# A change to a kernel

A Trainium2 kernel in Tile. Each change is traced through the code before it is run; then its result is given, and at the end why.

## The inputs

From the reference program:

~~~python
D_MODEL = 1024
BATCH = 1
SEQ = 512
DEPTH = 2
GRID_W = 64
CTX_LEN = 256
N_MIXERS = 2
N_ATTN_LAYERS = (DEPTH + N_MIXERS - 1) // N_MIXERS
N_RET_LAYERS = DEPTH // N_MIXERS
HEAD_DIM = 64
N_HEADS = D_MODEL // HEAD_DIM
N_KV_HEADS = N_HEADS // 4
GQA_GROUP = N_HEADS // N_KV_HEADS
WINDOW = 128
ATTN_BLOCK = 128
ATTN_PROJ = (N_HEADS + 2 * N_KV_HEADS) * HEAD_DIM
RET_HEADS = D_MODEL // 256
RET_QK_DIM = D_MODEL // RET_HEADS
RET_V_DIM = 2 * D_MODEL // RET_HEADS
RET_VWIDTH = 2 * D_MODEL
RET_CHUNK = 128
RET_PROJ = 2 * D_MODEL + 2 * RET_VWIDTH
D_FF = -(-8 * D_MODEL // (3 * 256)) * 256
ROPE_BASE = 10000.0
EPS = 1e-6
NEG_INF = -1e30
kernel_name = 'hybrid_swa_sink_retention_dit'
_drawn_inputs = setup_inputs
def setup_inputs(seed: int = 0) -> dict:
    key = jax.random.key(seed)
    ks = jax.random.split(key, 19)
    f32 = jnp.float32
    def nrm(k, shape, scale):
        return jax.random.normal(k, shape, f32) * scale
    gamma = 1.0 - 2.0 ** (-5.0 - np.arange(RET_HEADS))
    decay_init = jnp.asarray(np.log(gamma / (1.0 - gamma)), dtype=f32)
    return {
        'x': nrm(ks[0], (BATCH, SEQ, D_MODEL), 1.0),
        'c': nrm(ks[1], (BATCH, D_MODEL), 1.0),
        'ctx': nrm(ks[2], (BATCH, CTX_LEN, D_MODEL), 1.0),
        'c_ctx': nrm(ks[3], (D_MODEL,), 1.0),
        'ada_w': nrm(ks[4], (DEPTH, D_MODEL, 6 * D_MODEL), 0.5 * D_MODEL ** -0.5),
        'ada_b': nrm(ks[5], (DEPTH, 6 * D_MODEL), 0.02),
        'norm1_g': 1.0 + nrm(ks[6], (DEPTH, D_MODEL), 0.02),
        'norm2_g': 1.0 + nrm(ks[7], (DEPTH, D_MODEL), 0.02),
        'ffn_w_in': nrm(ks[8], (DEPTH, D_MODEL, 2 * D_FF), D_MODEL ** -0.5),
        'ffn_w_out': nrm(ks[9], (DEPTH, D_FF, D_MODEL), D_FF ** -0.5),
        'attn_w_qkv': nrm(ks[10], (N_ATTN_LAYERS, D_MODEL, ATTN_PROJ), D_MODEL ** -0.5),
        'attn_q_norm': 1.0 + nrm(ks[11], (N_ATTN_LAYERS, HEAD_DIM), 0.02),
        'attn_k_norm': 1.0 + nrm(ks[12], (N_ATTN_LAYERS, HEAD_DIM), 0.02),
        'attn_sink': nrm(ks[13], (N_ATTN_LAYERS, N_HEADS), 0.5),
        'attn_w_o': nrm(ks[14], (N_ATTN_LAYERS, N_HEADS * HEAD_DIM, D_MODEL), (N_HEADS * HEAD_DIM) ** -0.5),
        'ret_w_qkvg': nrm(ks[15], (N_RET_LAYERS, D_MODEL, RET_PROJ), D_MODEL ** -0.5),
        'ret_decay_logit': decay_init[None, None, :] + nrm(ks[16], (N_RET_LAYERS, 2, RET_HEADS), 0.01),
        'ret_gn_g': 1.0 + nrm(ks[17], (N_RET_LAYERS, RET_VWIDTH), 0.02),
        'ret_w_o': nrm(ks[18], (N_RET_LAYERS, RET_VWIDTH, D_MODEL), RET_VWIDTH ** -0.5),
    }
def setup_inputs(seed=0):
    import zlib
    import numpy as np
    out = dict(_drawn_inputs(seed))
    spreads = {}
    factors = {'norm1_g': 7.681,
     'norm2_g': 6.412,
     'attn_q_norm': 8.0,
     'attn_k_norm': 8.0,
     'attn_sink': 8.0,
     'ret_gn_g': 8.0}
    for name, (base, spread) in spreads.items():
        noise = np.random.default_rng([zlib.crc32(name.encode()), seed]).standard_normal(out[name].shape)
        drawn = base * np.exp(spread * noise) if base else spread * noise
        out[name] = jnp.asarray(drawn.astype(out[name].dtype))
    for name, factor in factors.items():
        out[name] = (out[name] * factor).astype(out[name].dtype)
    return out
~~~

## The kernel

This version passes the check below. Parts that the changes do not touch are left out, as marked.

~~~python
import math
from contextlib import ExitStack
import concourse.bass as bass
import concourse.tile as tile
from concourse import mybir
from concourse._compat import with_exitstack
F32 = mybir.dt.float32
F32R = mybir.dt.float32r
BF16 = mybir.dt.bfloat16
AF = mybir.ActivationFunctionType
ALU = mybir.AluOpType
P = 128
D = 1024
KT = D // P
SX = 512
SC = 256
# ... lines 17 to 27 left out
HALVES = (slice(0, 256), slice(256, 512))
C_ADAB = 0
# ... lines 30 to 42 left out
def dit_kernel(ctx, tc, xT, cT, crow, small, consts, masks, tabs0, tabs1, jtab, adaQ, adaN, adaT, wst, out):
    nc = tc.nc
    mult, add, sub = ALU.mult, ALU.add, ALU.subtract
    PSUM = bass.MemoryType.PSUM
    NTOK = (SX, SC)
    grid = ctx.enter_context(tc.tile_pool(name="grid", bufs=1, side="right"))
    nc.vector.memset(grid.tile([P, 56], F32, name="off_grid"), 0.0)
    cp = ctx.enter_context(tc.tile_pool(name="cp", bufs=1, reuse_waits="tile"))
    rp = ctx.enter_context(tc.tile_pool(name="rp", bufs=1, reuse_waits="tile"))
    psJ = ctx.enter_context(tc.tile_pool(name="psJ", bufs=1, reuse_waits="tile", space=PSUM))
    def T(pool, cols, tag, bufs, dt=F32):
        return pool.tile([P, cols], dt, tag=tag, bufs=bufs, name=tag)
    def pj(n=512):
        return T(psJ, 512, "pj", 2)[:, :n]
# ... lines 57 to 63 left out
    mods = {(l, s): cp.tile([P, 6, 8], F32, name=f"mod{l}{s}") for l in range(2) for s in range(2)}
# ... lines 65 to 75 left out
    def after(ins, others):
        for o in others:
            tc.add_manual_dep(ins.ins, o.ins.name, order, reason="table set turn")
    def ln_exp_turn():
        pre = nc.scalar.preload_act_table_set("natural_log_exp_and_others")
        after(pre, turn["silu"])
        turn.update(pre=pre, lnexp=[], silu=[])
    def lnexp(*args, **kw):
        ins = nc.scalar.activation(*args, **kw)
        after(ins, [turn["pre"]])
        turn["lnexp"].append(ins)
        return ins
    def silu(out_, in_):
        ins = nc.scalar.activation(out_, in_, AF.Silu)
        after(ins, turn["silu"][:1] or turn["lnexp"])
        turn["silu"].append(ins)
    def fold_gain(l, s, which, d0=0, d1=8):
        g0 = (2 * l + which) * 8
        nc.vector.scalar_tensor_tensor(acol[l, s, which][:, d0:d1], mods[l, s][:, 3 * which + 1, d0:d1], 1.0,
                                       gm2[:, g0 + d0:g0 + d1], add, mult)
    wpos, wsel, ring = [0], [0], []
    def w_raw(pool=None, bufs=2):
        raw = T(pool or rp, 1024, "wraw", bufs)
        nc.sync.dma_start(raw, wst[wpos[0]])
# ... lines 100 to 102 left out
        bufs = own
# ... lines 104 to 109 left out
    def next_w(pool, own=2, raw=None, behind=(), late=()):
        raw = raw or w_raw()
        w = w_parts(pool, own)
        after(split(raw, *w, behind), late)
# ... lines 114 to 129 left out
    def split(t, hi, lo, behind=()):
        after(nc.scalar.copy(hi, t), behind)
        return nc.vector.tensor_tensor(lo, t, hi, op=sub)
    def load_stream(s, engines=(nc.sync, nc.sync)):
# ... lines 134 to 142 left out
        else:
            for k in range(0, KT, 2):
                t = T(rp, 512, "res", 12)
                nc.sync.dma_start(t.rearrange("p (a n) -> p a n", a=2), cT[:, k:k + 2, :])
                res += [t[:, 0:SC], t[:, SC:2 * SC]]
# ... lines 148 to 150 left out
    def t_hn(n):
        return T(rp, 512, "hn", 2)[:, :n]
    def t_y(s):
        return T(rp, NTOK[s], f"y{s}", 1)
    def neg_half_rstd(y, z, tot, count, behind=()):
        after(lnexp(y, tot, AF.Ln, scale=1.0 / count, bias=eps), behind)
        lnexp(y, y, AF.Exp, scale=-0.5)
        ins = nc.scalar.activation(z, y, AF.Square, scale=0.5 / math.sqrt(count))
# ... lines 159 to 162 left out
    def add_square(s, k, t, c=slice(None), eng=nc.vector, tmp=t_sq, fresh=True):
# ... lines 164 to 167 left out
        sq = tmp(NTOK[s])[:, c]
# ... lines 169 to 171 left out
    def rms(s, c=slice(None), bank=pj, behind=()):
# ... lines 173 to 175 left out
        after(nc.tensor.matmul(tot, ones, y, start=True, stop=True), behind)
# ... lines 177 to 182 left out
    def h_tiles(s):
        hi = t_h(s)
        if s == 0:
            return hi, t_h(s)
        return hi[:, 0:SC], hi[:, SC:2 * SC]
    def modulate(l, s, which, k, res, h, c=slice(None), t=None, behind=()):
        y = ssq[s][:, c]
        if t is None:
            t = t_hn(y.shape[1])
        after(nc.vector.scalar_tensor_tensor(t, res[k][:, c], acol[l, s, which][:, k:k + 1], y, mult, mult), behind)
        hi, lo = h[0][:, c], h[1][:, c]
        b = mods[l, s][:, 3 * which, k:k + 1]
        nc.scalar.activation(hi, t, AF.Identity, bias=b)
        return nc.vector.scalar_tensor_tensor(lo, t, b, hi, add, sub)
# ... lines 197 to 202 left out
    def gated_add(s, l, part, d, o, res):
        return nc.vector.scalar_tensor_tensor(res[d], o, mods[l, s][:, part, d:d + 1], res[d], mult, add)
# ... lines 205 to 210 left out
    def ada_tile(l, part, d, streams, cr, behind, room):
# ... lines 212 to 214 left out
        for s in streams:
            junk = T(rp, 1024, "y0", 1, BF16) if l else T(room, 1024, "junk", 1, BF16)
            res.append(nc.vector.tensor_tensor_reduce(junk, w, cr[:, s * 1024:(s + 1) * 1024], 1.0,
                                                      sm_t[:, C_ADAB + l * 48 + j:C_ADAB + l * 48 + j + 1], mult, add,
                                                      mods[l, s][:, part, d:d + 1]))
            after(res[-1], behind)
# ... lines 221 to 235 left out
    after(nc.scalar.preload_act_table_set("silu_and_others"), turn["lnexp"])
    def unit_load(u):
        w = []
        for kk in range(4):
            w.append(T(st_p, 1024, "adan", 8))
            nc.sync.dma_start(w[kk], adaN[u, kk])
        return [t[:, a * 512:(a + 1) * 512] for t in w for a in range(2)]
    def ada_unit(u, w, bank=pT, ccol=ccol):
# ... lines 244 to 251 left out
        def finish():
# ... lines 253 to 255 left out
            for s in range(2):
                nc.vector.tensor_tensor(mods[0, s][:, part, d0:d0 + 4], tv[:, s, :],
# ... lines 258 to 265 left out
    def ada_quarter(q, w, fill):
# ... lines 267 to 281 left out
        bias = sm_t[:, C_ADAB:C_ADAB + 16].rearrange("p (f d) -> p f d", f=2)[:, :, 2 * q:2 * q + 2]
        def columns(s):
            col = mods[0, s][:, 0:2, 2 * q:2 * q + 2]
            nc.vector.tensor_tensor(col, tv[:, s, 0], bias, op=add)
# ... lines 286 to 297 left out
    def load_w(pool, tag, bufs):
        raw.append(T(pool, 1024, tag, bufs))
        nc.sync.dma_start(raw[-1], wst[wpos[0]])
# ... lines 301 to 304 left out
    def split_low():
        i = lows.pop(0)
        nc.vector.tensor_tensor(wkv[i][1], raw[i], wkv[i][0], op=sub)
    lows = [0, 1, 2, 3]
# ... lines 309 to 320 left out
    mtmp = [t_hn(min(4, NM - i) * P) for i in range(0, NM, 4)]
# ... lines 322 to 328 left out
    kvx = [pj(), pj()]
# ... lines 330 to 333 left out
    def squares0(s):
        for k in range(KT):
            add_square(s, k, res0[s][k], tmp=(lambda n: T(st_p, 512, "hs", 3)[:, :n], lambda n: T(st_p, SC, "sc", 2)[:, :n])[s])
# ... lines 337 to 341 left out
    def hidden0(s, *ks, between=()):
        y, ts = ssq[s], []
        for k in ks:
# ... lines 345 to 351 left out
            nc.scalar.activation(h[s][k][0], ts[-1], AF.Identity, bias=mods[0, s][:, 0, k:k + 1])
        for b in between:
            b()
        for k, t in zip(ks, ts):
            nc.vector.scalar_tensor_tensor(h[s][k][1], t, mods[0, s][:, 0, k:k + 1], h[s][k][0], add, sub)
    def keys(s, q):
        for j in range(2):
            o = kvx[j] if s == 0 else kvc[:, j * SC:(j + 1) * SC]
# ... lines 360 to 365 left out
    def values(s, q, tiles=None):
        first = None
        for t in tiles or ((0, 1, 2, 3), (4, 5))[s]:
            tok = slice((t - 4 * s) * P, (t - 4 * s) * P + P)
            o = kvv[t // 2][:, t % 2 * 256:t % 2 * 256 + 256]
            for k in (2 * q, 2 * q + 1):
                cs = slice((k % 4) * 256, (k % 4) * 256 + 256)
                (whi, wlo), (hi, lo) = wkv[2 + q // 2], h[s][k]
                for i, (a, b) in enumerate(((hi, whi), (hi, wlo), (lo, whi))):
# ... lines 375 to 378 left out
    with tc.manual_schedule(engines={mybir.EngineType.PE, mybir.EngineType.DVE, mybir.EngineType.Activation}):
        for n in (SX, SX, SX, SX, 256):
# ... lines 381 to 384 left out
        busy(SX)
# ... lines 386 to 431 left out
    kx, kc = {}, {}
# ... lines 433 to 435 left out
    for a, b, o in zip(kn, ksq, (kvx[0], kvc, kvx[1])):
        nc.scalar.activation(b, o, AF.Square)
        nc.scalar.activation(a, o, AF.Identity, scale=qk_gain[:, 1:2])
# ... lines 439 to 450 left out
    def key_parts(e, src, tag="k", bufs=8):
# ... lines 452 to 456 left out
        nc.vector.tensor_tensor(k1[64:128, :], src, hi_same, op=sub)
        nc.vector.tensor_tensor(k2[0:64, :], src, hi_same, op=sub)
        return k1, k2
    q, stats = {}, {}
    def make_q(j, raw=None):
# ... lines 462 to 464 left out
        else:
            rows = [[T(ap, 656, "pr", PRB, F32R)[:, :512] for _ in range(2)] for _ in range(2)]
            for i, (hi, lo) in enumerate(rows):
                split(raw[:, i * 512:(i + 1) * 512], hi, lo)
# ... lines 469 to 471 left out
        def part(s, k0, k1):
            if k0 == 0:
                o[s] = pj(NTOK[s])
            for k in range(k0, k1):
                mm3(o[s], parts_of(k), h[s][k], k == 0, k == KT - 1)
        def shape(s):
            n = NTOK[s]
            sq, qn = t_sq(n), t_hn(n)
            nc.scalar.activation(qn, o[s], AF.Identity, scale=qk_gain[:, 0:1])
# ... lines 481 to 491 left out
            else:
                qa, qb = qa[:, 0:SC], qa[:, SC:2 * SC]
            nc.scalar.copy(qa[0:64, :], qn[0:64, :])
            nc.scalar.copy(qb[64:128, :], qn[64:128, :])
            nc.vector.tensor_tensor(qa[64:128, :], qn[0:64, :], qa[0:64, :], op=sub)
            nc.vector.tensor_tensor(qb[0:64, :], qn[64:128, :], qb[64:128, :], op=sub)
            q[2 * j, s] = qa
            q[2 * j + 1, s] = qb
        def norms():
            tot = pj(12)
# ... lines 502 to 509 left out
            for e in range(2):
                hd = 2 * j + e
                nc.vector.tensor_scalar(ue[:, e], ue[:, e], nsink[:, hd:hd + 1], -4.0 / HD, op0=mult, op1=mult)
                stats[hd] = qs
# ... lines 514 to 524 left out
    with tc.manual_schedule(engines={mybir.EngineType.PE}):
        after(values(0, 2), [last_key])
# ... lines 527 to 535 left out
        for e in range(2):
            k1, k2 = key_parts(e, kn[1], "kc", 4)
            kc[e], kc[2 + e] = ((k1[:, c], k2[:, c]) for c in HALVES)
# ... lines 539 to 544 left out
    vt = []
    for t in range(6):
        v = T(akv, 256, "v", 6)
        nc.scalar.copy(v, kvv[t // 2][:, t % 2 * 256:t % 2 * 256 + 256])
        vt.append(v)
# ... lines 550 to 555 left out
    class Block:
# ... lines 557 to 562 left out
        def score(self, i):
            g, s, b, n = self.g, self.s, self.b, len(self.keys) * P
            hd, nl = 4 * g + i, len(self.lk) * P
# ... lines 566 to 568 left out
            qt = q[hd, s][:, b * P:(b + 1) * P]
            pt = T(ap, 656, "pr", PRB)[:, :n + 1]
            top = stats[hd][:, 1, c + hd % 2:c + hd % 2 + 1]
            nc.gpsimd.tensor_copy(pt[:, n:n + 1], top)
            lo, x0 = st[:, i % 2:i % 2 + 1], self.lk[0] * P if nl else 0
            if nl == 384:
                runs = [(nl, SC, 5 * P, [(0, SC, kc)]), (0, nl, 2 * P, [(0, nl, kx)])]
            elif nl == 0:
                runs = [(0, SC, 5 * P, [(0, SC, kc)])]
            elif b == 0:
                runs = [(0, n, 3 * P, [(0, nl, kx), (nl, SC, kc)])]
            else:
                runs = [(0, n, 0, [(0, SC, kc), (SC, nl, kx)])]
            for c0, w, m0, parts in runs:
                bank = pS()[:, :w]
                for p0, pw, kk in parts:
                    for r in range(2):
                        keys = kk[g][r] if kk is kc else kk[g][r][:, x0:x0 + pw]
                        nc.tensor.matmul(bank[:, p0:p0 + pw], qt, keys, start=r == 0, stop=r == 1)
                nc.vector.tensor_tensor_reduce(pt[:, c0:c0 + w], bank, mask[:, m0:m0 + w], 1.0, top, add, ALU.min, lo)
                top = lo
# ... lines 590 to 592 left out
            y = stats[hd][:, 0, c:c + 2]
            nc.vector.scalar_tensor_tensor(st[:, 2:4], st[:, 0:2], -1.0, y, mult, mult)
            for e in range(2):
                pt = self.pr[i - 1 + e]
                lnexp(pt, pt, AF.Exp, scale=y[:, e:e + 1], bias=st[:, 2 + e:3 + e], accum_out=st[:, 4 + e:5 + e])
# ... lines 598 to 614 left out
        def output(self):
            g, s, b = self.g, self.s, self.b
            O = pO()[:, :256]
            for ki, (t, tt) in enumerate(zip(self.keys, self.tt)):
                vg = vt[t][:, g * HD:(g + 1) * HD]
# ... lines 620 to 624 left out
            if g == NKV - 1:
# ... lines 626 to 628 left out
                for e in range(2):
                    hi, lo = o_t[s][2 * g + e]
                    cs = slice(b * P, b * P + P)
                    split(O[:, e * P:e * P + P], hi[:, cs], lo[:, cs])
# ... lines 633 to 645 left out
    def splits_o(g, s, bp):
        def head(e):
            def go(behind):
# ... lines 649 to 651 left out
                hi, lo = o_t[s][2 * g + e]
                cs = slice(bp * 256, bp * 256 + 256)
                split(src, hi[:, cs], lo[:, cs], behind)
# ... lines 655 to 667 left out
    after(nc.scalar.activation(t1, dec, AF.Abs), [turn["pre"]])
    lnexp(t1, t1, AF.Exp, scale=-1.0)
# ... lines 670 to 687 left out
    def context_out(d, w):
        o = pj(SC)
# ... lines 690 to 699 left out
    for g in range(NKV):
        final = g == NKV - 1
        for i, (s, b) in enumerate((latent + context, latent + context, mixed, late)[g]):
# ... lines 703 to 706 left out
            if (g, i) >= SPLIT_AT:
                first = len(parts_o) == 18
                for _ in range(PARTS_AT[g, i]):
                    parts_o.pop(0)([copy])
# ... lines 711 to 722 left out
    WIDE = SX + SC
    THIRDS = (slice(0, 384), slice(384, WIDE))
# ... lines 725 to 729 left out
    for d4 in range(0, KT, 4):
# ... lines 731 to 734 left out
        for d in range(d4, d4 + 4):
            o = pj(SX)
# ... lines 737 to 739 left out
            if (0, d) in WO_ADA:
                last_ada = ada_tile(0, *ada_wo.pop(0), (0, 1), cr, [ins], wo_p)
        for d in range(d4, d4 + 4) if d4 else ():
            ins = context_out(d, w[d - d4])
            if d == 4:
                after(last_ada[1], [ins])
# ... lines 746 to 749 left out
    def product(o, a, b, c0, first):
        for k in range(4):
            ws = slice(c0 + k * P, c0 + (k + 1) * P)
            (whi, wlo), (xhi, xlo) = (t[:, ws] for t in b), a(k)
            for i, (p, r) in enumerate(((whi, xhi), (wlo, xhi), (whi, xlo))):
                nc.tensor.matmul(o, p, r, start=first and k + i == 0, stop=k == 3 and i == 2,
                                 skip_group_check=not first)
    def quarter_sums(g, u, behind=()):
        l_, r_ = slice(0, 512), slice(512, 1024)
        after(nc.vector.tensor_tensor(g[:, l_], u[:, l_], g[:, l_], op=sub), behind)
        nc.vector.tensor_tensor(u[:, l_], u[:, r_], u[:, l_], op=sub)
        nc.vector.tensor_tensor(u[:, r_], u[:, r_], g[:, l_], op=sub)
        nc.vector.tensor_tensor(g[:, r_], g[:, r_], u[:, r_], op=sub)
    for s in range(2):
        fold_gain(0, s, 1)
    F = ExitStack()
    psF = F.enter_context(tc.tile_pool(name="psF", bufs=1, reuse_waits="tile", space=PSUM))
    Q = ExitStack()
    hq = Q.enter_context(tc.tile_pool(name="hq", bufs=1, reuse_waits="tile", side="right"))
    fp = F.enter_context(tc.tile_pool(name="fp", bufs=1, reuse_waits="tile"))
    quarter = lambda: T(hq, 768, "aq", 20, F32R)
    parts = lambda t: (t[:, 0:384], t[:, 384:768])
    bank = lambda n: T(psF, 512, n, 2)[:, 0:384]
    fp32 = [T(ep, 2 * WIDE, "act", 5) for _ in range(4)]
    tm = [fp32[k % 4][:, k // 4 * WIDE:(k // 4 + 1) * WIDE] for k in range(KT)]
    A = {(k, 0): parts(T(ep, 768, "aq", 8, F32R)) for k in range(KT)}
    A.update({(k, 1): parts(quarter()) for k in range(KT)})
    def latent_shape():
        h1 = THIRDS[0]
        for k in range(KT):
            t, b, (hi, lo) = tm[k], mods[0, 0][:, 3, k:k + 1], A[k, 0]
            nc.vector.scalar_tensor_tensor(t[:, 0:SX], xr[k], acol[0, 0, 1][:, k:k + 1], ssq[0], mult, mult)
            ins = nc.scalar.activation(hi, t[:, h1], AF.Identity, bias=b)
            end = nc.vector.scalar_tensor_tensor(lo, t[:, h1], b, hi, add, sub)
        return ins, end
    context_shifts = []
# ... lines 786 to 792 stand in the diff
                ins = nc.scalar.activation(t, t, AF.Identity, bias=mods[0, s][:, 3, k:k + 1])
                if s:
                    context_shifts.append(ins)
                else:
                    after(ins, [last_shape])
            split(tm[k][:, THIRDS[1]], *A[k, 1])
    park = T(fp, 2048, "crow", 1)
    def token_sums():
# ... lines 801 to 806 stand in the diff
            nc.vector.tensor_tensor(park[:, k * 384:(k + 1) * 384], t2[:, h1], t1[:, h1], op=sub)
            for n, t in ((1, t2[:, h2]), (3, t1[:, h2]), (2, t1[:, h1])):
                S[n, k] = parts(quarter())
                split(t, *S[n, k])
    def last_sum():
        for k in range(4):
            S[4, k] = parts(quarter())
            split(park[:, k * 384:(k + 1) * 384], *S[4, k])
    S = {}
    operand = {"11": lambda k: A[k, 0], "12": lambda k: A[k + 4, 0], "22": lambda k: A[k + 4, 1],
               **{n: (lambda k, n=n: S[n, k]) for n in (1, 2, 3, 4)}}
    def new_act():
        return T(ep, 2 * WIDE, "act", 5, F32R)
    def finish_half(a, i, t, up):
        nc.vector.tensor_tensor(t, t, up, op=mult)
        c = THIRDS[i]
        return split(t, a[:, c], a[:, c.start + WIDE:c.stop + WIDE])
    def project_half(w, i, tag):
        o = bank(tag)
        project(w, [A[k, i] for k in range(KT)], o)
        return o
    def gate_half(w, i):
        t = t_hn(384)
        silu(t, project_half(w, i, "X"))
        return t
    def plain(w, ts=()):
        a = new_act()
        ts = [*ts, *(gate_half(w[0], i) for i in range(len(ts), 2))]
        for i in range(2):
            finish_half(a, i, ts[i], project_half(w[1], i, "Y"))
        return a
    def first_two(w, w1):
        a, ts = new_act(), []
        for i in range(2):
            X, Y = bank("X"), bank("Y")
# ... lines 842 to 845 left out
            if i == 0:
                for shift in context_shifts:
                    after(shift, turn["silu"][-1:])
# ... lines 849 to 853 left out
    def ada_next(behind):
        if ada_q:
            ada_tile(*ada_q.pop(0), cr, [behind], fp)
    def seven():
        g, u = raw_turn(), raw_turn()
        l_, r_ = slice(0, 512), slice(512, 1024)
        b11 = w_parts(fp, 1)
        split(g, *b11)
        t1 = T(fp, 512, "bhi", 1, F32R), T(fp, 512, "blo", 1, F32R)
        nc.vector.tensor_tensor(g[:, l_], u[:, l_], g[:, l_], op=sub)
        split(g[:, l_], *t1)
        nc.vector.tensor_tensor(g[:, l_], u[:, r_], g[:, l_], op=sub)
        nc.vector.tensor_tensor(g[:, r_], g[:, r_], g[:, l_], op=sub)
        b24 = w_parts(fp, 1)
        half = split(g, *b24)
        nc.vector.tensor_tensor(u[:, l_], u[:, r_], u[:, l_], op=sub)
        b3 = w_parts(fp, 1)
        split(u, *b3)
        if cr:
            ada_next(half)
        X, Y, Z = bank("X"), bank("Y"), bank("Z")
        c11, c12, c22, c21 = t_hn(384), t_hn(384), t_sq(384), t_sq(384)
# ... lines 876 to 894 left out
    streams = ((0, xr, slice(0, SX)), (1, cres, slice(SX, WIDE)))
    ctx_sum = []
    def square_and_stats(s, d, t):
# ... lines 898 to 900 left out
        if d == 1:
            ln_exp_turn()
            rms(0)
            ctx_sum.append(pj(SC))
        for k in ((d - 2,) if 1 < d < KT - 1 else range(KT - 3, KT) if d == KT - 1 else ()):
            sq = t_sq(SC)
            nc.scalar.activation(sq, cres[k], AF.Square)
            nc.tensor.matmul(ctx_sum[0], ones, sq, start=k == 0, stop=k == KT - 1, skip_group_check=True)
    def spare_w(late=()):
        raw, w = w_raw(), (T(fp, 1024, "wraw", 1, F32R), T(fp, 1024, "adaw", 1, F32R))
        after(split(raw, *w), late)
        return w
    def output(acts, final):
# ... lines 914 to 916 left out
        def one(s, res, c, d):
            while len(w) * nd <= d:
                w.append(spare_w() if final and len(w) == 2 else next_w(fp, 1, raw_turn()))
            wd = w[d // nd]
            o = bank("X" if final else "Z")[:, 0:SC] if s else pj()
            for k in range(gsz):
                c0 = k * nd * P + (d % nd) * P
                mm3(o, (wd[0][:, c0:c0 + P], wd[1][:, c0:c0 + P]),
                    (acts[k][:, c], acts[k][:, c.start + WIDE:c.stop + WIDE]), k == 0, k == gsz - 1)
# ... lines 926 to 938 left out
    def unit(u):
# ... lines 940 to 945 left out
        return ada_unit(u, w, pj, columns)
# ... lines 947 to 959 left out
    for gsz in FFN_GROUPS:
        acts = []
        for i in range(gsz):
            if f < PLAIN:
                acts.append(first[f])
                if f == 1:
                    ends.pop(0)()
            else:
# ... lines 968 to 971 left out
                if f == PLAIN:
                    ends.pop(0)()
# ... lines 974 to 977 left out
            if i == 0 and prev is not None:
                output(prev, False)
            f += 1
        prev = acts
    assert not ada_q
    Q.close()
    H = ExitStack()
    hpool[0] = H.enter_context(tc.tile_pool(name="hR", bufs=1, reuse_waits="tile", side="right"))
    wsel[0] = 0
    output(prev, True)
    F.close()
    E.close()
    for l, s, w in ((1, 0, 0), (1, 1, 0), (1, 0, 1)):
        fold_gain(l, s, w)
    R = ExitStack()
    hS = H.enter_context(tc.tile_pool(name="hS", bufs=1, reuse_waits="tile", side="right"))
    psR = R.enter_context(tc.tile_pool(name="psR", bufs=1, reuse_waits="tile", space=PSUM))
    qw = R.enter_context(tc.tile_pool(name="qw", bufs=1, reuse_waits="tile"))
    qa = R.enter_context(tc.tile_pool(name="qa", bufs=1, reuse_waits="tile"))
    qp = R.enter_context(tc.tile_pool(name="qp", bufs=1, reuse_waits="tile"))
    W4 = lambda n: T(psR, 512, n, 2)
    hpool[1] = qp
    h_sum = [(T(hS, 512, "sA", 16, F32R), T(hS, 512, "sA", 16, F32R)) for _ in range(KT)]
    h_first = [T(hpool[0], 512, "aq", 12, F32R) for _ in range(4)]
    h_rest = [(T(hpool[0], 512, "aq", 12, F32R), T(hpool[0], 512, "aq", 12, F32R)) for _ in range(4)]
    chunk_base = wpos[0]
    def chunk(i, own=False):
        raw = T(qw, 1024, "wx", 4) if own else T(rp, 1024, "wraw", 2)
        nc.sync.dma_start(raw, wst[i])
        return raw
    def split_chunk(raw, behind=()):
# ... lines 1009 to 1015 stand in the diff
        def of(n):
            if isinstance(n, int):
                return lambda k: [a[:, HALVES[n % 2 if n < 3 else n == 3]] for a in sums[2 * k + (n in (2, 3))]]
            return lambda k: first(4 * (n[1] == "2") + k, int(n[0]) - 1)
        return of
    def token_sums(hm, part, sh2, sums, behind=()):
        q1, q2 = HALVES
        shift = mods[1, 0][:, part]
        nc.vector.tensor_tensor(sh2[:, 0:4], shift[:, 0:4], shift[:, 4:8], op=add)
        for k in range(4):
            t1, t2 = hm[k], hm[k + 4]
            after(nc.vector.scalar_tensor_tensor(t2[:, q2], t1[:, q2], sh2[:, k:k + 1], t2[:, q2], add, add), behind)
            nc.vector.tensor_tensor(t1[:, q2], t1[:, q1], t1[:, q2], op=sub)
            nc.vector.scalar_tensor_tensor(t1[:, q1], t2[:, q2], shift[:, k:k + 1], t1[:, q1], sub, sub)
            mid = split(t1, *sums[2 * k + 1])
            nc.vector.scalar_tensor_tensor(t2[:, q1], t2[:, q1], shift[:, k + 4:k + 5], t1[:, q1], add, sub)
            other_sums.append((t2, *sums[2 * k]))
        return mid
    def other_parts():
        while other_sums:
            split(*other_sums.pop(0))
    def first_quarters(k, half):
        if k < 4:
            return h_first[k][:, 0:SC], h_first[k][:, SC:2 * SC]
        return [a[:, HALVES[half]] for a in h_rest[k - 4]]
    quarter_of = operands(first_quarters, h_sum)
    def latent_norm(ks, behind=()):
        b, y = mods[1, 0], ssq[0]
        for k in ks:
            hm.append(t_qk(F32))
            t = hm[k]
            after(nc.vector.scalar_tensor_tensor(t, xr[k], acol[1, 0, 0][:, k:k + 1], y, mult, mult), behind)
            c = HALVES[0] if k < 4 else slice(0, SX)
            hi, lo = first_quarters(k, 0) if k < 4 else h_rest[k - 4]
            nc.scalar.activation(hi, t[:, c], AF.Identity, bias=b[:, 0, k:k + 1])
            nc.vector.scalar_tensor_tensor(lo, t[:, c], b[:, 0, k:k + 1], hi, add, sub)
    h_ctx = []
    def context_norm(behind):
        ssq[1] = t_y(1)
        neg_half_rstd(ssq[1], t_sq(SC), ctx_sum[0], D, behind)
        h, last = norm_mod(1, 1, 0, cres)
        h_ctx.extend(h)
        return last
    def context_half(i):
        return lambda k: h_ctx[4 * i + k]
    def product_q(o, a, w, first):
        for k in range(4):
            xhi, xlo = a(k)
            for e in range(2):
                ws = slice(k * 256 + e * P, k * 256 + e * P + P)
                for i, (p, r) in enumerate(((w[0], xhi), (w[1], xhi), (w[0], xlo))):
                    ins = nc.tensor.matmul(o[:, e * SC:(e + 1) * SC], p[:, ws], r, start=first and k + e + i == 0,
                                           stop=k == 3 and i == 2, skip_group_check=True)
        return ins
    def product_v(os, a, w, first, tiles=(0, 1), by_k=False):
        for t, k in ((t, k) for k in range(4) for t in tiles) if by_k else ((t, k) for t in tiles for k in range(4)):
            tok = slice(t * P, t * P + P)
            whi, wlo = (p[:, k % 2 * 512:k % 2 * 512 + 512] for p in w[k // 2])
            xhi, xlo = (x[:, tok] for x in a(k))
            for i, (p, r) in enumerate(((xhi, whi), (xhi, wlo), (xlo, whi))):
# ... lines 1076 to 1090 stand in the diff
        jt = T(qp, 1152, "rj", 1)
        nc.sync.dma_start(jt, jtab)
        lf, lb = lg[:, hd:hd + 1], lg[:, 4 + hd:5 + hd]
        nlb = dcol[:, 3, hd:hd + 1]
        dx, dcx, dt_ = T(qa, 896, "dx", 1), T(qa, 640, "dcx", 1), t_hn(256)
        after(lnexp(dx[:, 512:896], jt[:, 128:512], AF.Exp, scale=lf), behind)
        lnexp(dx[:, 0:384], jt[:, 0:384], AF.Exp, scale=nlb, bias=dcol[:, 2, hd:hd + 1])
        lnexp(dt_[:, 0:128], jt[:, 640:768], AF.Exp, scale=lf)
        lnexp(dt_[:, 128:256], jt[:, 768:896], AF.Exp, scale=lb)
        nc.vector.tensor_tensor(dt_, dt_, jt[:, 896:1152], op=mult)
        nc.vector.tensor_tensor(dx[:, 384:512], dt_[:, 0:128], dt_[:, 128:256], op=add)
        lnexp(dcx, jt[:, 0:640], AF.Exp, scale=lf, bias=dcol[:, 0, hd:hd + 1])
        sums = []
        for c in (slice(0, 320), slice(320, 640)):
            e = t_hn(320)
            lnexp(e, jt[:, c], AF.Exp, scale=nlb, bias=dcol[:, 1, hd:hd + 1])
            sums.append(nc.vector.tensor_tensor(dcx[:, c], dcx[:, c], e, op=add))
        if hd == 0:
            strip_sums.extend(sums)
        return dx, dcx
    strip_sums = []
    def rope_tables():
        t = T(qp, 1152, "rj", 1)[:, 0:1024]
        nc.sync.dma_start(t.rearrange("p (a n) -> p a n", a=2), tabs1)
        return t[:, 0:512], t[:, 512:1024]
    def first_weights_v(hd):
        return [split_chunk(chunk(chunk_base + 16 * hd + 4 + i)) for i in range(2)]
    def values_first(w, by_k=False):
        Y = [W4("Z"), W4("Z")]
        ins = product_v(Y, quarter_of("11"), w, True, by_k=by_k)
        vt = [T(rp, 512, "res", 12) for _ in range(4)]
        for t in range(2):
            nc.scalar.copy(vt[t], Y[t])
        return w, Y, vt, ins
    def context_values(w):
        c = [pj(), pj()]
        product_v(c, context_half(0), w, True)
        return c
    latent_norm(range(2))
    wsel[0] = 2
    b11 = first_weights_v(0)
    latent_norm(range(2, KT), [last_split[0]])
    b11, Yv, vt, ins = values_first(b11, True)
    normed = context_norm([ins])
    for hd in range(RH):
        bq = chunk_base + 16 * hd
        bv, bg = bq + 4, bq + 8
        def other_values():
            b21 = [split_chunk(chunk(bv + i)) for i in (2, 3)]
            Xv = [W4("X"), W4("X")]
            product_v(Xv, quarter_of("12"), b21, True)
            for t in range(2):
                nc.vector.tensor_tensor(vt[t], vt[t], Xv[t], op=add)
            c = cv if hd else context_values(b11)
            product_v(c, context_half(1), b21, False)
            vt.extend((T(rp, 512, "y0", 1), T(qp, 512, "vc", 1)))
            for t in range(2):
                nc.scalar.copy(vt[4 + t], c[t])
        if hd == 0:
            other_values()
        r11, r21 = chunk(bq), chunk(bq + 1)
        k11, k21 = split_chunk(r11), split_chunk(r21)
        if hd == 0:
            sums = token_sums(hm, 0, T(qp, 64, "sh2", 1), h_sum, [normed])
            dx, dcx = strips(0, [sums])
        cos1, sin1 = rope_tables()
        Y, X, kc = W4("Y"), W4("X"), W4("X")
        kt, qt = [[T(qa, 512, "gate", 4) for _ in range(2)] for _ in range(2)]
        halves = lambda o: enumerate((o[:, 0:SC], o[:, SC:2 * SC]))
        product_q(Y, quarter_of("11"), k11, True)
        for e, o in halves(Y):
            nc.scalar.copy(kt[e][:, HALVES[0]], o)
        product_q(X, quarter_of("12"), k21, True)
        later = [nc.vector.tensor_tensor(kt[e][:, HALVES[0]], kt[e][:, HALVES[0]], o, op=add)
                 for e, o in halves(X)]
        product_q(kc, context_half(0), k11, True)
        product_q(kc, context_half(1), k21, False)
        kch = []
# ... lines 1169 to 1174 stand in the diff
        nc.vector.tensor_tensor(r11, q12, r11, op=add)
        w2 = split_chunk(r11, () if hd else [sums])
        other_parts()
        nc.vector.tensor_tensor(r21, r21, r11, op=sub)
        nc.vector.tensor_tensor(r11, q22, r11, op=sub)
        w1 = split_chunk(r11)
        first = [] if hd else [last_split[0]]
# ... lines 1182 to 1189 stand in the diff
            nc.scalar.copy(qt[e][:, HALVES[0]], o)
        product_q(Y2, quarter_of(1), w1, True)
        for e, o in halves(Y2):
            nc.scalar.copy(qt[e][:, HALVES[1]], o)
        product_q(Y, quarter_of(3), w3, False)
        for e, o in halves(Y):
            nc.vector.tensor_tensor(qt[e][:, HALVES[1]], qt[e][:, HALVES[1]], o, op=add)
        product_q(Y2, quarter_of(4), w22, False)
        for e, o in halves(Y2):
            nc.vector.tensor_tensor(qt[e][:, HALVES[0]], qt[e][:, HALVES[0]], o, op=add)
# ... lines 1200 to 1207 stand in the diff
        for i in range(2):
            g12.append(chunk(bg + i, True))
            g22 = chunk(bg + 2 + i, True)
            v11.append(chunk(bv + i))
# ... lines 1212 to 1223 stand in the diff
            nc.scalar.copy(gate[t], Yv[t])
# ... lines 1225 to 1241 stand in the diff
                khi, klo = kk[i]
                qhi, qlo = qh[i]
                nc.tensor.matmul(so, khi[:, tok], qhi, start=i == 0, stop=False)
                nc.tensor.matmul(so, khi[:, tok], qlo, start=False, stop=False)
                nc.tensor.matmul(so, klo[:, tok], qhi, start=False, stop=i == 1)
            sd = t_hn(SX)
            dec_ap = dx[:, 384 - 128 * mm:896 - 128 * mm] if s == 0 else dcx[:, 128 - 128 * mm:640 - 128 * mm]
            nc.vector.scalar_tensor_tensor(sd, so, 1.0 / 16.0, dec_ap, mult, mult)
            ss = T(qw, 1024, "wx", 4, F32R)
            split(sd, ss[:, 0:512], ss[:, 512:])
            return (v[:, 0:512], v[:, 512:]), (ss[:, 0:512], ss[:, 512:])
        def accumulate(m, v, sc):
            for n in range(4):
                ns = slice(n * P, n * P + P)
                nc.tensor.matmul(ov[n], sc[0][:, ns], v[0], start=m == 0, stop=False)
# ... lines 1257 to 1262 stand in the diff
            accumulate(m - 1, *pend)
            pend = cur
        accumulate(5, *pend)
# ... lines 1266 to 1272 stand in the diff
        last = hd == RH - 1
        product_v(Zg, quarter_of(1), w1, True)
        for t in range(2):
            nc.vector.tensor_tensor(gate[2 + t], gate[2 + t], Zg[t], op=add)
        product_v(Zg, quarter_of(4), w22, False, (0,))
        if hd:
            ln_exp_turn()
        small_t = T(rp, 256, "y1", 1)
        mv = small_t[:, 0:64]
        mean, var = mv[:, 0:8:2], mv[:, 1:8:2]
        r, z = mv[:, 8:12], mv[:, 12:16]
        for n in range(4):
            bst = small_t[:, 64 + 16 * n:70 + 16 * n]
            nc.vector.bn_stats(bst, ov[n])
            nc.vector.bn_aggr(mv[:, 2 * n:2 * n + 2], bst)
        lnexp(r, var, AF.Ln, bias=eps)
        lnexp(r, r, AF.Exp, scale=-0.5)
        nc.vector.tensor_tensor(z, r, r, op=mult)
        nc.vector.scalar_tensor_tensor(z, var, EPS, z, add, mult)
        nc.vector.tensor_scalar(z, z, -0.5, 1.5, op0=mult, op1=add)
        nc.vector.tensor_tensor(r, r, z, op=mult)
        for n in (2, 3, 0, 1):
            nc.vector.tensor_scalar(ov[n], ov[n], mv[:, 2 * n:2 * n + 1], r[:, n:n + 1], op0=sub, op1=mult)
        if not last:
            dx, dcx = strips(hd + 1)
        def gated(n):
            silu(gate[n], gate[n])
            nc.vector.tensor_tensor(gate[n], ov[n], gate[n], op=mult)
        tps, turns = [], []
        yt = [(t_qk(), t_qk()) for _ in range(4)]
        def transposes(i):
# ... lines 1304 to 1308 left out
        def turned(c):
            for e, (hi, lo) in enumerate(yt):
                gn = sm_t[:, C_GN + hd * 4 + e:C_GN + hd * 4 + e + 1]
                turns.append(nc.scalar.activation(hi[:, c], tps[e][:, c], AF.Identity, scale=gn))
                nc.vector.scalar_tensor_tensor(lo[:, c], tps[e][:, c], gn, hi[:, c], mult, sub)
# ... lines 1314 to 1322 left out
        if not last:
            b11, Yv, vt, ins = values_first(first_weights_v(hd + 1))
            transposes(1)
            transposes(0)
            turned(slice(0, SX))
            cv = context_values(b11)
        wpos[0] = chunk_base + 16 * hd + 12
        w = []
        def out_tile(d, c, tags="XY"):
            while len(w) * 2 <= d:
                w.append(next_w(hpool[0]))
            oo = (W4(tags[d % 2]) if tags[d % 2] != "j" else pj())[:, c]
# ... lines 1335 to 1339 left out
            return nc.vector.scalar_tensor_tensor(xr[d][:, c], oo, mods[1, 0][:, 2, d:d + 1], xr[d][:, c], mult, add)
        if hd < RH - 1:
            for d in range(KT):
                out_tile(d, slice(0, SX))
            continue
        for i in range(4):
            if i < 2:
                raw = w_raw()
                w.append([[T(qp, 512, "hc", 8, F32R) for _ in range(2)] for _ in range(2)])
                for j in range(2):
                    split(raw[:, j * 512:(j + 1) * 512], w[i][0][j], w[i][1][j])
            else:
                w.append((T(rp, 1024, "whi", 2, F32R), T(rp, 1024, "wlo", 2, F32R)))
                split(w_raw(), *w[i], turns[3:4])
        H.close()
        hM, hW, hX = (ctx.enter_context(tc.tile_pool(name=n, bufs=1, reuse_waits="tile", side="right"))
                      for n in ("hM", "hW", "hX"))
        ahead = []
        def first_weights(room, behind=()):
            raw = w_raw()
            hi, lo = room()
            ahead.append((hi, lo))
            after(nc.scalar.copy(hi, raw), behind)
            nc.vector.tensor_tensor(lo, raw, hi, op=sub)
        wx_parts = lambda: (T(qw, 1024, "wx", 4, F32R), T(qw, 1024, "wx", 4, F32R))
        hW_parts = lambda: (T(hW, 1024, "whi", 2, F32R), T(hW, 1024, "wlo", 2, F32R))
        hm = [T(hM, 512, "hm", 8) for _ in range(KT)]
# ... lines 1367 to 1370 left out
        def second_norm(k, c, behind=()):
            return modulate(1, 0, 1, k, xr, hx[k], c, hm[k][:, c], behind)
        ln_exp_turn()
        for i, c in ((0, HALVES[1]), (1, HALVES[0])):
            for d in range(KT):
# ... lines 1376 to 1386 left out
                if i == 1 and d > 3:
                    after(ins, done[d - 4:d - 3])
# ... lines 1389 to 1392 left out
    def second_half(behind):
        norm_end.append(rms(0, HALVES[0], behind=behind))
# ... lines 1395 to 1411 left out
    def finish(go, uo):
        act, t = new_act(), t_hn(SX)
        silu(t, go)
        first_mult.append(nc.vector.tensor_tensor(t, t, uo, op=mult))
        first_end.append(split(t, *act))
# ... lines 1417 to 1430 left out
    def seven():
        g, u = w_raw(fp, 2), w_raw()
        b11 = w_parts(fp, 4)
        b22 = T(hM, 512, "hm", 8, F32R), T(hM, 512, "hm", 8, F32R)
        b14, b32 = w_parts(fp, 4), w_parts(fp, 4)
        split(g, *b11, norm_end)
        split(u[:, 512:1024], *b22, norm_end)
        quarter_sums(g, u, first_end[1:2])
        split(u, *b32, first_adds)
        split(g, *b14, first_adds)
        X, Y, Z = (T(psF, 512, n, 2)[:, 0:SC] for n in "XYZ")
        t, up = t_hn(SX), t_sq(SX)
# ... lines 1443 to 1462 left out
        split(t, *act)
        return act
    def output(acts, final):
# ... lines 1466 to 1468 left out
        for d in range(KT):
            while len(w) * nd <= d:
                w.append(next_w(fp, 4))
            wd = w[d // nd]
            o = pj()
# ... lines 1474 to 1477 left out
            if len(first_adds) < 2:
                first_adds.append(ins)
                after(first_mult[2], [ins])
# ... lines 1481 to 1484 left out
    for gsz in FFN_GROUPS:
        acts = []
        for i in range(gsz):
            if f < 2:
                acts.append(first[f])
            elif f == 2:
                w = [next_w(fp, behind=norm_end) for _ in range(2)]
                token_sums(hm, 3, sh2, sA)
# ... lines 1493 to 1504 left out
def _weight_stream(np, qkv, wo0, ffn_in, ffn_out, qkvg, wo1):
# ... lines 1506 to 1519 left out
    def ffn(w_in, w_out):
        def output(f0, gsz):
            nd = 1024 // (gsz * P)
            rows = w_out[f0 * P:(f0 + gsz) * P].reshape(gsz, P, D).transpose(1, 0, 2)
            for i in range(D // (nd * P)):
                ch.append(rows[:, :, i * nd * P:(i + 1) * nd * P].reshape(P, 1024))
        f0, prev = 0, None
        for gsz in FFN_GROUPS:
            for f in range(f0, f0 + gsz):
                ch.append(_cols(w_in, 128 * f, 128))
                ch.append(_cols(w_in, DFF + 128 * f, 128))
                if f == f0 and prev is not None:
                    output(*prev)
            prev = (f0, gsz)
            f0 += gsz
# ... lines 1535 to 1537 left out
    for hd in range(RH):
        k = qkvg[:, 1024 + 256 * hd:1280 + 256 * hd][:, perm].reshape(2, 4, P, 256).transpose(0, 2, 1, 3)
        q = qkvg[:, 256 * hd:256 * hd + 256][:, perm].reshape(2, 4, P, 256).transpose(0, 2, 1, 3)
        ch += [k[0].reshape(P, 1024), k[1].reshape(P, 1024), q[0].reshape(P, 1024), q[1].reshape(P, 1024)]
        for base in (2048, 4096):
            v = qkvg[:, base + 512 * hd:base + 512 * hd + 512].reshape(4, 2, P, 512).transpose(0, 2, 1, 3)
            ch += [v[i].reshape(P, 1024) for i in range(4)]
        rows = wo1[512 * hd:512 * hd + 512].reshape(4, P, D).transpose(1, 0, 2)
# ... lines 1546 to 1549 left out
def _angles(np, head_dim):
    ax = head_dim // 2
    inv = (np.float32(10000.0) ** (-np.arange(0, ax, 2, dtype=np.float32) / np.float32(ax))).astype(np.float32)
    pos = np.arange(SX)
# ... lines 1554 to 1582 left out
def _layout(np, x, c, ctx, c_ctx, ada_w, ada_b, norm1_g, norm2_g, ffn_w_in, ffn_w_out, attn_w_qkv,
            attn_q_norm, attn_k_norm, attn_sink, attn_w_o, ret_w_qkvg, ret_decay_logit, ret_gn_g, ret_w_o):
    f = np.float32
    xT = np.ascontiguousarray(x[0].T.reshape(KT, P, SX).transpose(1, 0, 2))
    cT = np.ascontiguousarray(ctx[0].T.reshape(KT, P, SC).transpose(1, 0, 2))
# ... lines 1588 to 1605 left out
    wst = _weight_stream(np, attn_w_qkv[0], attn_w_o[0], ffn_w_in, ffn_w_out, ret_w_qkvg[0], ret_w_o[0])
    return dict(xT=xT, cT=cT, crow=crow, small=small, consts=consts, masks=masks, tabs0=tabs0, tabs1=tabs1,
                jtab=jtab, adaQ=adaQ, adaN=adaN, adaT=adaT, wst=wst)
def kernel(**inputs):
# ... lines 1610 to 1619 left out
    args.append(nc.dram_tensor("out_0_dram", (P, KT, SX), F32, kind="ExternalOutput").ap())
# ... lines 1621 to 1624 left out
    return np.ascontiguousarray(y.transpose(1, 0, 2).reshape(D, SX).T)[None]
~~~

## The check

Each version is built for the chip and then run in the instruction-level simulator with its race detector on. The run must end, and the outputs must be finite and agree with the reference within bounds. A version can fail by a data race, a semaphore race, a deadlock, NaN or inf, wrong values, a read of memory that it has not written, or a refusal by the build. The simulator fills memory that was never written with NaN and refuses most reads of bytes that still belong to an earlier tile. Tile gives a tile its slot at its first write; tiles of one tag take their slots in the order in which the code first writes them, while other ready work may be reordered; a deadlock over slots is found when the kernel is built.

## Change 1, to the kernel above

~~~diff
--- before.py
+++ after.py
@@ -786,7 +786,7 @@
     def context_shape(behind):
         rms(1, behind=behind)
         for k in range(KT):
-            for s, c in ((0, slice(0, SX)), (1, slice(SX, WIDE))):
+            for s, c in ((0, slice(384, SX)), (1, slice(SX, WIDE))):
                 t = tm[k][:, c]
                 if s:
                     nc.vector.scalar_tensor_tensor(t, cres[k], acol[0, 1, 1][:, k:k + 1], ssq[1], mult, mult)
@@ -801,6 +801,8 @@
         h1, h2 = THIRDS
         for k in range(4):
             t1, t2 = tm[k], tm[k + 4]
+            for j in (k, k + 4):
+                nc.scalar.activation(tm[j][:, h1], tm[j][:, h1], AF.Identity, bias=mods[0, 0][:, 3, j:j + 1])
             nc.vector.tensor_tensor(t2[:, h2], t1[:, h2], t2[:, h2], op=add)
             nc.vector.tensor_tensor(t1[:, h2], t1[:, h1], t1[:, h2], op=sub)
             nc.vector.tensor_tensor(t1[:, h1], t2[:, h2], t1[:, h1], op=sub)
@@ -1009,7 +1011,7 @@
         w = w_parts(hpool[0])
         last_split[0] = split(raw, *w, behind)
         return w
-    last_split, hm, other_sums = [None], [], []
+    last_split, rope_end, rope_sum, hm, other_sums = [None], [None], [None], [], []
     def t_qk(dt=F32R):
         return T(hpool[0], 512, "qk", 8, dt)
     def operands(first, sums):
@@ -1076,15 +1078,15 @@
                 ins = nc.tensor.matmul(os[t], p, r, start=first and k + i == 0, stop=k == 3 and i == 2,
                                        skip_group_check=by_k or not first)
         return ins
-    def rope_pair(o, cos1, sin1):
+    def rope_pair(o, cos1, sin1, behind=()):
         res = []
         for op, f0, f1 in ((sub, cos1, sin1), (add, sin1, cos1)):
             a, b = t_hn(SX), t_sq(SX)
-            nc.vector.tensor_tensor(a, o[0], f0, op=mult)
-            nc.vector.tensor_tensor(b, o[1], f1, op=mult)
-            nc.vector.tensor_tensor(a, a, b, op=op)
+            after(nc.vector.tensor_tensor(a, o[0], f0, op=mult), behind)
+            after(nc.vector.tensor_tensor(b, o[1], f1, op=mult), behind)
+            rope_sum[0] = nc.vector.tensor_tensor(a, a, b, op=op)
             hi, lo = t_qk(), t_qk()
-            split(a, hi, lo)
+            rope_end[0] = split(a, hi, lo)
             res.append((hi, lo))
         return res
     def strips(hd, behind=()):
@@ -1169,6 +1171,8 @@
         for e, o in halves(kc):
             kk = T(qp, 512, "rkc", 2, F32R)
             later.append(split(o, kk[:, 0:SC], kk[:, SC:]))
+            if hd == 0:
+                strip_sums.append(later[-1])
             kch.append((kk[:, 0:SC], kk[:, SC:]))
         q12, q22 = chunk(bq + 2, True), chunk(bq + 3, True)
         nc.vector.tensor_tensor(q12, q22, q12, op=sub)
@@ -1182,8 +1186,6 @@
         for ins in later:
             after(ins, first)
         w3, w22, w4 = (split_chunk(r, first) for r in (q12, q22, r21))
-        while strip_sums:
-            after(strip_sums.pop(), [last_split[0]])
         Y2 = W4("Y")
         product_q(Y, quarter_of(2), w2, False)
         for e, o in halves(Y):
@@ -1200,8 +1202,8 @@
         product_q(Y, quarter_of("22"), w4, False)
         for e, o in halves(Y):
             nc.scalar.copy(kt[e][:, HALVES[1]], o)
-        qh = rope_pair(qt, cos1, sin1)
         if hd:
+            qh = rope_pair(qt, cos1, sin1)
             other_values()
         g12, w2, w4 = [], [], []
         v11 = []
@@ -1212,12 +1214,26 @@
             nc.vector.tensor_tensor(g12[i], g22, g12[i], op=sub)
             nc.vector.tensor_tensor(v11[i], g12[i], v11[i], op=add)
             w2.append(split_chunk(v11[i]))
-        w3 = [split_chunk(g) for g in g12]
-        for i in range(2):
-            v21 = chunk(bv + 2 + i, True)
-            nc.vector.tensor_tensor(v21, v21, v11[i], op=sub)
-            w4.append(split_chunk(v21))
+        if hd:
+            w3 = [split_chunk(g) for g in g12]
+            for i in range(2):
+                v21 = chunk(bv + 2 + i, True)
+                nc.vector.tensor_tensor(v21, v21, v11[i], op=sub)
+                w4.append(split_chunk(v21))
+        else:
+            ready, w3, lows = last_split[:], [], []
+            for g in g12:
+                w3.append(split_chunk(g))
+                lows += last_split
+            for i in range(2):
+                nc.scalar.activation(v11[i], v11[i], AF.Identity, scale=-1.0)
+                nc.gpsimd.dma_start(v11[i], wst[bv + 2 + i], accum_op=add)
+            qh = rope_pair(qt, cos1, sin1, ready)
+            for low in lows:
+                after(low, rope_sum)
         kh = rope_pair(kt, cos1, sin1)
+        while strip_sums:
+            after(strip_sums.pop(), rope_end)
         gate = [T(qa, 512, "gate", 4) for _ in range(4)]
         product_v(Yv, quarter_of(2), w2, False)
         for t in range(2):
@@ -1225,17 +1241,20 @@
         product_v(Yv, quarter_of(3), w3, False)
         for t in range(2):
             nc.scalar.copy(gate[2 + t], Yv[t])
+        if hd == 0:
+            w4 = [split_chunk(v, rope_end) for v in v11]
         def last_values(t):
             product_v(Yv, quarter_of("22"), w4, False, (t,))
             nc.scalar.copy(vt[2 + t], Yv[t])
-        last_values(0)
+        if hd:
+            last_values(0)
         ov = [W4("X"), W4("X"), W4("Y"), W4("Y")]
         def scores(m):
             s = 0 if m < 4 else 1
             mm = m - 4 * s
             tok = slice(mm * P, mm * P + P)
             v = T(qw, 1024, "wx", 4, F32R)
-            split(vt[m], v[:, 0:512], v[:, 512:])
+            after(split(vt[m], v[:, 0:512], v[:, 512:]), [] if hd else rope_end)
             so = pj()
             kk = kh if s == 0 else kch
             for i in range(2):
@@ -1257,6 +1276,8 @@
                 nc.tensor.matmul(ov[n], sc[0][:, ns], v[1], start=False, stop=False)
                 nc.tensor.matmul(ov[n], sc[1][:, ns], v[0], start=False, stop=m == 5)
         pend = scores(0)
+        if hd == 0:
+            last_values(0)
         last_values(1)
         for m in range(1, 6):
             cur = scores(m)
@@ -1266,7 +1287,7 @@
         w1 = []
         for i in range(2):
             g, v = chunk(bg + i), chunk(bv + i)
-            nc.vector.tensor_tensor(g, g, v, op=sub)
+            after(nc.vector.tensor_tensor(g, g, v, op=sub), [] if hd else rope_end)
             w1.append(split_chunk(g))
         w22 = [split_chunk(chunk(bg + 2 + i)) for i in range(2)]
         Zg = [W4("Z"), W4("Z")]
~~~

### Trace

1. The hunks in order.
   - Context shift: the latent slice in `context_shape` narrows from 0:512 to 384:512 of each `tm[k]`.
   - Layer-0 `token_sums`: ScalarE adds the bias on `h1` (0:384) of `tm[k]` and `tm[k+4]`.
   - New lists `rope_end` and `rope_sum`, each of one element.
   - `rope_pair` gains `behind` and records its last add and its last split.
   - `strip_sums` also receives the two context key splits for `hd == 0` (tag "rkc").
   - The release `after(strip_sums.pop(), [last_split[0]])` ahead of `Y2` goes away.
   - For `hd == 0` the query rope moves behind the value-weight splits.
   - For `hd == 0` `v21 - v11` becomes a negation plus an accumulating DMA, the low parts of `w3` wait on `rope_sum`, and `strip_sums` is released behind `rope_end`.
   - For `hd == 0` the split of `w4` and `last_values(0)` move later.
   - For `hd == 0` the low part of `split(vt[m], ...)` and the subtraction `g - v` wait on `rope_end`.

2. Does every column of `tm` still get its bias once? `latent_shape` writes `t[:, 0:SX]` without bias and forms `A[k, 0]` with the bias inside both instructions. `context_shape` now shifts 384:512, and `split(tm[k][:, THIRDS[1]], *A[k, 1])` reads 384:768, which is covered. `token_sums` with k=0 shifts tiles 0 and 4, k=1 shifts 1 and 5, and k=3 shifts 3 and 7: eight tiles, once each. The first use, `t2[:, h2] = t1[:, h2] + t2[:, h2]`, reads only the already shifted columns. The next one reads `t1[:, h1]`, after the new shift of that tile. The in-place write against the earlier read by `lo` in `latent_shape` is a tracked hazard. The call sites are in lines left out. On the printed lines the values agree.

3. Is the accumulating DMA legal and correct? `nc.gpsimd.dma_start(v11[i], wst[bv + 2 + i], accum_op=add)` goes out from GpSimd; the Trainium skill's DMA page permits accumulation only on the software path, which GpSimd is. The destination is a "wraw" tile in SBUF. It held v11, was read by the split into `w2`, and was then negated by `scale=-1.0`. Afterwards it holds v21 − v11, the same value as the old subtraction. The same page warns that nothing holds the bytes between an accumulate's read and write; the ScalarE negation before it and the split after it are both Tile-tracked accesses of that tile, so neither overlaps it. The values agree.

4. Do the moved consumers keep their operands? `w4` for head 0 is built by `[split_chunk(v, rope_end) for v in v11]` before `last_values(0)` is called. The split order w2, w3, w4 is unchanged. `Yv` lies in tag "Z" and `ov` in "X" and "Y", so running `last_values(0)` after `scores(0)` changes no bank. The `vt[2]` that it writes is first read by `scores(2)`, and the loop starts with `scores(1)`. That order holds.

5. Direction of the added edges. `after(ins, others)` makes `ins` follow `others`: `after(pre, turn["silu"])` puts the table preload behind the silus. A forward edge, where the earlier written instruction follows a later one, was already in use: the removed loop tied the strip sums to a split written after them. So the new edges need a check for cycles, including the edges from slots.

6. The strip sums. In `strips`, every temporary is in tag "hn":
   `dt_ = t_hn(256)`, then in the loop `e = t_hn(320)` twice.
   `t_hn` is `T(rp, 512, "hn", 2)[:, :n]`: two slots. Call these tiles h1 (`dt_`), h2 (`e` of 0:320) and h3 (`e` of 320:640). h1 is freed after the add into `dx[:, 384:512]`. h2 and h3 are each read only by `nc.vector.tensor_tensor(dcx[:, c], dcx[:, c], e, op=add)`, which is sums[0] and sums[1]. For head 0 both are put in `strip_sums`.

7. Which "hn" tiles follow? The printed lines between `strips(0, [sums])` and the ropes use `W4`, "rj", "gate", "rkc", chunks and splits, none of them "hn". The next is in `rope_pair(qt, cos1, sin1, ready)`: `a, b = t_hn(SX), t_sq(SX)`, first written by `nc.vector.tensor_tensor(a, o[0], f0, op=mult)`. That is h4, then h5 for the second pass; the key rope takes h6 and h7.

8. Can h4 get a slot? Slots go in write order: h2 and h3 precede h4, and with h1 released they hold both slots. h4 needs the release of h2 or h3, so sums[0] or sums[1] must have run. The changed code says, after `kh = rope_pair(kt, cos1, sin1)`:
   `while strip_sums: after(strip_sums.pop(), rope_end)`.
   At this point `rope_end[0]` is the low split of the key rope's second pass, reading h7. So sums[0] and sums[1] both follow an instruction that reads h7; h7 is first written after h6, h5 and h4; and h4 waits for sums[0] or sums[1]. This is a closed cycle.

9. Is there a way out? The loop pops all four entries, so both sums are tied. Reordering of ready work cannot help, since no sum is ready before `rope_end`. The other possible order, with h4 written before h2 or h3, is barred because tiles of one tag are first written in code order. Writing the h3 exponential late does not help: h4 stands behind it. In the earlier code the sums followed only the split of `r21`, which needs no "hn" tile after h3, so h2 and h3 were released before the ropes. The removed loop was that release.

10. The remaining edges, briefly. The context key splits in `strip_sums` write "rkc" tiles that only `scores(4)` and `scores(5)` read. They do hold the bank of `kc`, one of two "X" banks, until `rope_end`, and `ov` asks for both "X" banks later; alone that is a delay. The low parts of `w3` following `rope_sum` need only the query rope, which rests on `ready` (the low split of `w2[1]`) and on products written earlier; no cycle appears there apart from "hn". Inside `w_parts` some lines are left out, so its slot count is not judged.

11. Weighing. The bias move, the accumulate and the later `last_values(0)` close. The strip sums do not: two "hn" slots are held by tiles whose only readers are ordered behind the ropes, and the ropes need those slots. This holds on every schedule and is met while the build allocates slots, before any value is computed. The forecast is a deadlock.

Verdict before the run: it deadlocks (chance of passing: 4 in 100).

### Result

The version deadlocked.

~~~text
DeadlockException: Deadlock detected!
Tile rj_10390 (needed by I-10391, InstDMACopy from kernel.py::1094) is waiting for a slot of tag 'rj' (without tag= or offset=, a tile's tag is its name) of pool 'qp' (bufs=1); all of that tag's slots are held by rj_9691.
Tile wraw_10301 (needed by I-10302, InstDMACopy from kernel.py::1008) is waiting for a slot of tag 'wraw' (without tag= or offset=, a tile's tag is its name) of pool 'rp' (bufs=2); all of that tag's slots are held by wraw_9977, wraw_9989.
Tile hn_10009 (needed by I-10011, InstTensorTensor from kernel.py::1085) is waiting for a slot of tag 'hn' (without tag= or offset=, a tile's tag is its name) of pool 'rp' (bufs=2); all of that tag's slots are held by hn_9685, hn_9688.
Tile sq_10028 (needed by I-10030, InstTensorTensor from kernel.py::1086) is waiting for a slot of tag 'sq' (without tag= or offset=, a tile's tag is its name) of pool 'rp' (bufs=2); all of that tag's slots are held by sq_10010, sq_10019.
Tile gate_10046 (needed by I-10074, InstTensorCopy from kernel.py::1240) is waiting for a slot of tag 'gate' (without tag= or offset=, a tile's tag is its name) of pool 'qa' (bufs=4); all of that tag's slots are held by gate_10045, gate_9696, gate_9697, gate_9698.
If the tiles on a line above must be live at the same time, raise bufs= for their tag or give some of them another tag.
  line 1642, in kernel: with tile.TileContext(nc) as tc:
~~~

## Trying a fix

Steps 6 to 9 found it: `hn_9685` and `hn_9688` are the two `e` tiles, and `hn_10009` is the query rope's first `a`, written at line 1085. The repair must release both strip sums before the ropes; the context key splits can still follow `rope_end`.

~~~diff
--- before.py
+++ after.py
@@ -1187,4 +1187,7 @@
             after(ins, first)
         w3, w22, w4 = (split_chunk(r, first) for r in (q12, q22, r21))
+        for ins in strip_sums[:2]:
+            after(ins, [last_split[0]])
+        del strip_sums[:2]
         Y2 = W4("Y")
         product_q(Y, quarter_of(2), w2, False)
~~~

The first two entries are the strip sums, so they again follow only the split of `r21`, which needs no later "hn" tile; both slots return before the ropes. The two context splits stay behind `rope_end` and hold an "X" bank that only `ov` wants afterwards. The waits on "rj", "sq", "gate" and "wraw" look like consequences. The risk left is a second cycle through the unprinted slots of `w_parts`, or a fault at the accumulating DMA, both hidden so far. Chance of passing: 72 in 100.

The patched version passed the check.

The run confirms that releasing both strip sums behind the split of `r21` ends the deadlock, and that the rest builds and agrees; the patched version was not run on a chip. It cures the fault, but gives up placing these sums behind the ropes; the low parts of the context key splits keep that place. "Only `ov`" is too narrow: `out_tile(d, c, tags="XY")` also takes "X" banks later. "Must release both" is too strict: one free slot would end this cycle, since each "hn" tile of the ropes is released after its own pass's split. What frees the sums is that they leave the loop behind `rope_end`; the edge behind the split of `r21` only restores their earlier place.

## Why change 1 failed

The deciding rule comes from the check's text and the message: a tile waits until its tag has a free slot, and tiles of one tag are first written in code order. Before the change, `after(strip_sums.pop(), [last_split[0]])`, ahead of `Y2`, tied the additions only to a split that needs no further "hn" tile, so both slots could come back without the ropes. The fault is the new edge behind `rope_end`; the removal of the old edge, which could only delay the additions, made no deadlock.

On a chip. The build stops while the instructions are being ordered, so no program exists and nothing reaches a chip.

The trace in hindsight. The forecast was right. Step 8 decided it, with step 6 supplying the two held slots; the message confirms "hn" with two holders. Three steps contain a false statement. Step 9 calls the removed loop the release of the slots, as step 1 calls its line a release; that line only added a wait, and the new edge alone closes the cycle. Step 6, harmlessly, says "every temporary is in tag "hn"", but `jt = T(qp, 1152, "rj", 1)` is also a tile local to `strips`. The four entries in `strip_sums` recount as two additions plus two context key splits. Step 10 left the slots of `w_parts` unjudged because lines are left out, and step 2 left the call sites open; the message settles neither, but the patched version builds and agrees with both as they stand. Step 3 rests on Tile tracking the accumulating transfer, which no printed line shows; the race detector raised nothing against it in the patched version.

To carry over. When a change ties the last reader of a tile behind a later-written instruction, check whether that instruction, or anything it waits for, must first write a new tile of the same tag, counting its `bufs`.
